# A change to a kernel

A Trainium2 kernel in raw Bass. Each change is traced through the code before it is run; then its result is given, and at the end why.

## The inputs

From the reference program:

~~~python
D_MODEL = 1024
BATCH = 1
SEQ = 512
DEPTH = 1
CHUNK = 64
EPS = 1e-6
GMLP_BLOCK = 128
GMLP_GROUPS = 4
GMLP_GROUP_DIM = 128
GMLP_WIDTH = GMLP_GROUPS * GMLP_GROUP_DIM
HG_HEADS = 8
HG_DK = 128
HG_DV = D_MODEL // HG_HEADS
HG_WIDTH = HG_HEADS * HG_DK
HG_VWIDTH = HG_HEADS * HG_DV
N_BRANCH = 2
D_FF = 4 * D_MODEL
IN_SPLITS = (GMLP_WIDTH, GMLP_WIDTH, HG_WIDTH, HG_WIDTH, HG_VWIDTH, HG_VWIDTH, D_MODEL, D_MODEL)
IN_COLS = sum(IN_SPLITS)
DEPTH_2 = 2
N_EVEN = (DEPTH_2 + 1) // 2
N_ODD = DEPTH_2 // 2
D_FF_2 = 2816
N_MOD = 9
ATT_HEADS = 4
ATT_QK_DIM = 64
ATT_V_DIM = 2 * ATT_QK_DIM
QK_COLS = ATT_HEADS * 2 * ATT_QK_DIM
ATT_WIDTH = ATT_HEADS * ATT_V_DIM
Q_BLOCK = 128
POOL_WINDOWS = (2, 4, 8, 16)
POOL_GROUPS = len(POOL_WINDOWS)
POOL_WIDTH = D_MODEL // 2
POOL_GROUP_DIM = POOL_WIDTH // POOL_GROUPS
AB_IN_WIDTH = 2 * QK_COLS + ATT_WIDTH + POOL_WIDTH
MIX_WIDTH = ATT_WIDTH + POOL_WIDTH
CONV_WIDTH = D_MODEL
CONV_K = 3
_drawn_inputs = setup_inputs
def setup_inputs(seed=0):
    out = dict(first_inputs(seed))
    for name, value in second_inputs(seed + 1).items():
        if name != "x":
            out[name + "_2"] = value
    return out
def setup_inputs(seed=0):
    import zlib
    import numpy as np
    out = dict(_drawn_inputs(seed))
    spreads = {}
    factors = {'gmlp_ln_g': 2.988,
     'gmlp_ln_b': 7.623,
     'hg_norm_g': 2.676,
     'qk_norm_g_2': 8.0,
     'lambda_q1_2': 64.0,
     'lambda_k1_2': 200.0,
     'lambda_q2_2': 4.299,
     'lambda_k2_2': 2.82,
     'subln_g_2': 2.913}
    for name, (base, spread) in spreads.items():
        noise = np.random.default_rng([zlib.crc32(name.encode()), seed]).standard_normal(out[name].shape)
        drawn = base * np.exp(spread * noise) if base else spread * noise
        out[name] = __import__('jax').numpy.asarray(drawn.astype(out[name].dtype))
    for name, factor in factors.items():
        out[name] = (out[name] * factor).astype(out[name].dtype)
    return out
~~~

## The kernel

This version passes the check below. Parts that the changes do not touch are left out, as marked.

~~~python
from contextlib import ExitStack
import concourse.bass as bass
from concourse import mybir
F32 = mybir.dt.float32
F32R = mybir.dt.float32r
I32 = mybir.dt.int32
U8 = mybir.dt.uint8
ALU = mybir.AluOpType
ACT = mybir.ActivationFunctionType
AX = mybir.AxisListType
ds = bass.ds
P = 128
EPS = 1e-6
class Steps:
    def __init__(self, sem, names, reps=1, base=0):
        self.sem, self.names, self.base, self.per = sem, list(names), base, len(names)
# ... lines 17 to 24 left out
    def after(self, name, i=0):
        k = self.base + self.place[name] + 1
        return k + i * self.per if isinstance(i, int) else i * self.per + k
    def before(self, i=0):
        return self.base + i * self.per if isinstance(i, int) else i * self.per + self.base
def at(reg, stride, const):
    return reg * stride + const
# ... lines 32 to 37 left out
):
    _, S, D = x.shape
    DK = D // P
    NT = S // P
    PAN = 2 * P
    UNIT = DK * PAN
    GW = gmlp_ln_g.shape[1]
    FF = w_ff1.shape[2]
    FFG = FF // D
    FF2 = ffn_wg_2.shape[3]
    PAIRS = D // PAN
# ... lines 49 to 57 left out
    U_HG = 0
    U_GM = U_HG + 4 * PAIRS
    U_MIX = U_GM + 4
    U_OUT = U_MIX + 4 * PAIRS
    U_FF = U_OUT + 4
    u = U_FF + 8 * FFG
    GROUPS = []
# ... lines 65 to 68 left out
    U_FFN = {}
    U_AB = U_ABO = U_C = U_CO = 0
    for l in range(2):
        for j in range(2):
            if j == 1:
                if l == 0:
                    U_AB, U_ABO, u = u, u + 8, u + 12
                else:
                    U_C, U_CO, u = u, u + 12, u + 16
# ... lines 78 to 80 left out
    U_END = u
    assert U_END % 2 == 0
    ctx = ExitStack()
    with ctx:
# ... lines 85 to 93 left out
        def sem(name):
            return ctx.enter_context(nc.semaphore(name))
        xT = sb("xT", [P, DK, S], F32)
        w_raw = sb("w_raw", [P, 2, UNIT], F32)
        w_hi = sb("w_hi", [P, 2, UNIT], F32R)
        w_lo = sb("w_lo", [P, 2, UNIT], F32R)
# ... lines 100 to 179 left out
        po = ctx.enter_context(nc.psum_tensor("po", [P, 2, 2, S], F32))
# ... lines 181 to 187 stand in the diff
        vec_landed = sem("vec_landed")
        consts_ready = sem("consts_ready")
# ... lines 190 to 212 left out
        NORMS = ["mix", "ffn", "final", "00", "01", "02", "10", "11", "12"]
        norm_act, norm_dve, norm_pe = {}, {}, {}
        ba = bd = 0
        for n, name in enumerate(NORMS):
            split = name != "final"
# ... lines 218 to 342 left out
        def taken(eng, un, banks=2):
            s = un % 2
            eng.wait_ge(out_taken[s], un - s + 2 + banks)
        def wait_x(eng, name, k):
            if name == "mix":
                eng.wait_ge(s_pre_dve, pre_dve.after(f"x{k}"))
            elif name == "00":
                eng.wait_ge(norm_dve["final"].sem, norm_dve["final"].after(f"x{k}"))
# ... lines 351 to 354 left out
        def _(sp):
# ... lines 356 to 372 left out
            def load(slot, free, src):
                if free is not None:
                    sp.wait_ge(lo_done, free)
# ... lines 376 to 389 left out
            with sp.Fori(1, PAIRS + 1) as i:
                for k, (w, o) in enumerate(((win, GA), (wua, 0), (win, GB), (wub, 0))):
                    load(k % 2, at(i, 8, 2 * (U_MIX + k - 4) - 2), w[:, :, ds(i * PAN + (o - PAN), PAN)])
            def square(w, u0, n=4):
                v = view(w)
                with sp.Fori(0, n // 2) as i:
                    for k in range(2):
                        load(k, at(i, 4, 2 * (u0 + k) - 2), v[:, :, ds(i * 2 * PAN + k * PAN, PAN)])
            square(w_out[0], U_OUT)
            wf1 = view(w_ff1[0])
            wf2 = w_ff2[0].rearrange("(g k p) n -> g p k n", p=P, k=DK)
            with sp.Fori(0, FFG) as g:
                for k in range(4):
                    load(k % 2, at(g, 16, 2 * (U_FF + k) - 2), wf1[:, :, ds(g * D + k * PAN, PAN)])
                for k in range(4):
                    load(k % 2, at(g, 16, 2 * (U_FF + 4 + k) - 2),
                         wf2[ds(g, 1), :, :, k * PAN:(k + 1) * PAN].rearrange("g p k n -> p (g k) n"))
            def ffn(l, j):
                vg, vu = view(ffn_wg_2[l, j]), view(ffn_wu_2[l, j])
                r0 = 0
                for g, n in enumerate(GROUPS):
                    u0 = U_FFN[l, j, g]
                    with sp.Fori(0, n // 2) as i:
                        load(0, at(i, 4, 2 * u0 - 2), vg[:, :, ds(i * PAN + r0, PAN)])
                        load(1, at(i, 4, 2 * u0), vu[:, :, ds(i * PAN + r0, PAN)])
                    square(ffn_wd_2[l, j, r0:r0 + n * P, :], u0 + n)
                    r0 += n * P
            ffn(0, 0)
            square(w_in_ab_2[0], U_AB, 8)
            square(w_out_ab_2[0], U_ABO)
            ffn(0, 1)
            ffn(1, 0)
            wc = view(w_in_c_2[0])
            with sp.Fori(1, PAIRS // 2 + 1) as i:
                for m in range(6):
                    o = (D, 2 * D, 0)[m % 3] + (m // 3) * PAN
                    load(m % 2, at(i, 12, 2 * (U_C + m - 6) - 2), wc[:, :, ds(i * 2 * PAN + (o - 2 * PAN), PAN)])
            square(w_out_c_2[0], U_CO)
            ffn(1, 1)
# ... lines 429 to 434 left out
        def _(pool):
            pool.memset(ones[:, :], 1.0).then_inc(consts_ready, 1)
            pool.memset(half_ones[:, :], 0.0).then_inc(consts_ready, 1)
            pool.memset(ident[:, :], 0.0).then_inc(consts_ready, 1)
            pool.memset(causal[:, :], 0.0).then_inc(consts_ready, 1)
            pool.wait_ge(consts_ready, 4)
            pool.affine_select(out=ident[:, :], in_=ident[:, :], compare_op=ALU.not_equal, fill=1.0, base=0,
                               pattern=[[-1, P]], channel_multiplier=1).then_inc(consts_ready, 1)
            pool.affine_select(out=causal[:, :], in_=causal[:, :], compare_op=ALU.is_ge, fill=-1e30, base=0,
                               pattern=[[-1, P]], channel_multiplier=1).then_inc(consts_ready, 1)
            for h in range(2):
                pool.wait_ge(consts_ready, 6 + h)
                pool.memset(half_ones[64 * h:64 * h + 64, 64 * h:64 * h + 64], 1.0).then_inc(consts_ready, 1)
            pool.wait_ge(consts_ready, 8)
            pool.iota(xor_i[:, :], pattern=[[0, P]], base=0, channel_multiplier=1).then_inc(consts_ready, 1)
            pool.iota(col_i[:, :], pattern=[[1, P]], base=0, channel_multiplier=0).then_inc(consts_ready, 1)
            pool.iota(dif_i[:, :], pattern=[[1, P]], base=0, channel_multiplier=-1).then_inc(consts_ready, 1)
# ... lines 452 to 471 stand in the diff
            for g, w in enumerate(WIN):
                src = pu[:, g, :]
                sh = 1
                for m in range(w.bit_length() - 1):
# ... lines 476 to 478 left out
                    elif g:
                        pool.wait_ge(s_win, win_pool.after(f"pf{g - 1}"))
                    else:
                        pool.wait_ge(s_a_act, at_act.after("rs3"))
                        taken(pool, U_AB + 3)
                        taken(pool, U_AB + 2)
# ... lines 485 to 492 left out
                    .then_inc(s_win, win_pool.one(f"pm{g}"))
# ... lines 494 to 500 stand in the diff
                pe.wait_ge(lo_done, at(un, 2, 1))
                pe.wait_ge(out_taken[slot], at(un, 1, 2 - slot))
                if wait_hi is not None:
                    for k in range(kc):
                        wait_hi(k)
                        if k == DK // 2:
                            pe.wait_ge(lo_done, at(un, 2, 2))
                        for b in range(2):
                            c = slice(k * PAN + b * P, k * PAN + (b + 1) * P)
                            pe.matmul(po[:, slot, b, :], w_hi[:, slot, c], hi[:, k, :], start=(k == 0), stop=False)
                            pe.matmul(po[:, slot, b, :], w_lo[:, slot, c], hi[:, k, :], start=False, stop=False)
                        wait_k(k)
                        for b in range(2):
                            c = slice(k * PAN + b * P, k * PAN + (b + 1) * P)
                            mm = pe.matmul(po[:, slot, b, :], w_hi[:, slot, c], lo[:, k, :],
# ... lines 516 to 522 left out
                if wait_k is None:
                    order = [(k, b) for b in range(2) for k in ks]
                for k, b in order:
                    if between is not None and (k, b) == (ks[0], 1):
                        between()
                    if wait_k is not None and b == 0:
                        wait_k(k)
                    if k >= DK // 2 and not half_seen:
                        half_seen = True
                        pe.wait_ge(lo_done, at(un, 2, 2))
                    wh = w_hi[:, slot, k * PAN + b * P:k * PAN + (b + 1) * P]
                    wl = w_lo[:, slot, k * PAN + b * P:k * PAN + (b + 1) * P]
# ... lines 535 to 540 left out
            def product_tokens(slot, un, wait_k=None, between=None):
                pe.wait_ge(lo_done, at(un, 2, 1))
                pe.wait_ge(out_taken[slot], at(un, 1, 2 - slot))
                o = po[:, slot, :, :].rearrange("p b (t n) -> p (b t) n", n=PAN)
                for t in range(NT):
                    if between is not None and t == NT // 2:
                        between()
                    for k in range(DK):
                        if wait_k is not None and t == 0:
                            wait_k(k)
                        if t == 0 and k == DK // 2:
                            pe.wait_ge(lo_done, at(un, 2, 2))
                        ah, al = a_hi[:, k, t * P:(t + 1) * P], a_lo[:, k, t * P:(t + 1) * P]
                        wh, wl = w_hi[:, slot, k * PAN:(k + 1) * PAN], w_lo[:, slot, k * PAN:(k + 1) * PAN]
# ... lines 555 to 570 left out
            pe.wait_ge(consts_ready, 14)
# ... lines 572 to 588 left out
            def sixteenth(slot, un, tokens, j):
                if j == 0:
                    pe.wait_ge(lo_done, at(un, 2, 2))
                    pe.wait_ge(out_taken[slot], at(un, 1, 2 - slot))
# ... lines 593 to 611 left out
            product(0, U_HG, DK, a_hi, a_lo, normed("mix"), wait_hi=normed_hi("mix"))
# ... lines 613 to 615 left out
            def pair(p, tokens):
# ... lines 617 to 622 left out
                for n, v in enumerate([LV] + list(range(LV))):
                    if v == LV:
                        pe.wait_ge(s_h_dve, hg_dve.before(p))
# ... lines 626 to 649 left out
                pe.wait_ge(out_taken[1], p * 4 + (U_HG + 6))
# ... lines 651 to 680 left out
            mm.then_inc(s_g_pe, gm_pe.one("mix"))
# ... lines 682 to 696 left out
            down(U_OUT, DK, lambda k: pe.wait_ge(s_m_dve, mix_dve.after("ml", k // 2)))
# ... lines 698 to 706 left out
            def hidden_group(g, first=False):
                u0 = g * 8 + U_FF
                for v in range(4):
                    product(v % 2, u0 + v, DK, a_hi, a_lo, normed("ffn") if first and v == 0 else None,
                            wait_hi=normed_hi("ffn") if first and v == 0 else None)
# ... lines 712 to 720 left out
            def ffn(l, j):
                name = f"{l}{2 * j}"
                norm_sum(name)
                if name == "00":
                    modulation(FFG - 1)
                for g, n in enumerate(GROUPS):
                    u0 = U_FFN[l, j, g]
                    with pe.Fori(0, n // 2) as i:
                        product(0, i * 2 + u0, DK, a_hi, a_lo, normed(name) if g == 0 else None,
                                wait_hi=normed_hi(name) if g == 0 else None)
                        product(1, i * 2 + u0 + 1, DK, a_hi, a_lo)
                    down(u0 + n, n, lambda k: pe.wait_ge(s_w_dve, ffn_dve[l, j, g].after("lo", k // 2)))
# ... lines 733 to 800 left out
            down(U_ABO, DK, lambda k: pe.wait_ge(s_a_dve, at_dve.after(f"pl{k - 4}" if k >= 4 else f"yl{k}")),
                 [4, 5, 6, 7, 0, 1, 2, 3])
            ffn(0, 1)
            ffn(1, 0)
            norm_sum("11")
            with pe.Fori(0, PAIRS // 2) as i:
# ... lines 807 to 809 left out
            down(U_CO, DK, lambda k: pe.wait_ge(s_c_dve, cv_dve.after(f"lo{k // 2}0")))
            ffn(1, 1)
            for t in range(NT):
                taken(pe, U_END - 1)
                taken(pe, U_END - 2)
# ... lines 815 to 821 left out
        def _(act):
            def done(un):
                act.wait_ge(chunk_done, at(un, 2, 2))
            def weight_hi(un, halves=(0, 1), s=0):
                for h in halves:
                    part = slice(h * UNIT // 2, (h + 1) * UNIT // 2)
                    if h == 0:
                        act.wait_ge(raw_landed[s], at(un - s, 8, 16))
                        if not (isinstance(un, int) and un < 2):
                            act.wait_ge(chunk_done, at(un, 2, -2))
                    act.activation(w_hi[:, s, part], w_raw[:, s, part], ACT.Copy).then_inc(hi_done, 1)
            def log_exp_table():
                act.preload_act_table_set("natural_log_exp_and_others")
            def norm(name, u0=None):
# ... lines 836 to 842 stand in the diff
                        act.wait_ge(nd.sem, nd.after(f"add{k - 2}"))
                    act.activation(sq[:, k % 2, :], xT[:, k, :], ACT.Square).then_inc(s_n_act, na.one(f"sq{k}"))
                if name == "mix":
                    weight_hi(0, s=0)
                act.wait_ge(s_n_pe, norm_pe[name].after("sum"))
                act.activation(rstd[:, :], pm[:, 0, :], ACT.Ln, bias=eps_col[:, :], scale=1.0 / D)\
                    .then_inc(s_n_act, na.one("ln"))
                act.wait_ge(s_n_act, na.after("ln"))
                act.activation(rstd[:, :], rstd[:, :], ACT.Exp, scale=-0.5).then_inc(s_n_act, na.one("rstd"))
                if name == "final":
                    weight_hi(u0 + 5, s=1)
                    return
                shift = norm_cols(name)[1]
                for k in range(DK):
                    act.wait_ge(nd.sem, nd.after(f"t{k}"))
                    act.activation(a_hi[:, k, :], nt[:, k % 2, :], ACT.Identity, bias=shift[:, k:k + 1])\
                        .then_inc(s_n_act, na.one(f"hi{k}"))
                    if k in (2, 4):
                        if name == "mix":
                            weight_hi(1, (k // 2 - 1,), s=1)
                        elif u0 is not None:
                            weight_hi(u0 + 5, (k // 2 - 1,), s=1)
# ... lines 865 to 868 left out
            norm("mix")
            def flat(buf):
                return buf.rearrange("p b n -> p (b n)")
            def evac(m, p):
                s = m % 2
                done(p * 4 + (U_HG + m))
# ... lines 875 to 880 left out
            def gate_step(p, step):
# ... lines 882 to 884 left out
                elif step == "l":
# ... lines 886 to 888 left out
                elif step == "eq":
                    done(p * 4 + (U_HG + 1))
                    act.activation(flat(sq[:, :, :]), flat(po[:, 1, :, :]), ACT.Exp, scale=-1.0)\
                        .then_inc(s_r_act, fr_act.one("eq"))
                elif step == "lq":
# ... lines 894 to 896 left out
                elif step == "rq":
# ... lines 898 to 900 left out
                elif step == "k":
                    act.wait_ge(s_r_dve, fr_dve.after("t", p))
                    act.activation(kk[:, :], ev[:, 0, :], ACT.Exp).then_inc(s_r_act, fr_act.one("k"))
                elif step == "qc":
                    act.wait_ge(out_taken[1], p * 4 + (U_HG + 4))
# ... lines 906 to 909 left out
            def output_gate_step(p, step):
                if step == "eo":
                    act.wait_ge(out_taken[0], p * 4 + (U_HG + 6))
# ... lines 913 to 1021 left out
            with act.Fori(0, PAIRS - 1) as p:
# ... lines 1023 to 1025 left out
            done(U_GM + 3)
            act.activation(gv[:, :, PAN:2 * PAN], po[:, 1, :, :].rearrange("p b (t n) -> p (b t) n", n=PAN), ACT.Gelu)\
                .then_inc(out_taken[1], 2)
            weight_hi(U_GM + 5, s=1)
# ... lines 1030 to 1040 left out
            with act.Fori(0, PAIRS) as i:
# ... lines 1042 to 1051 left out
            norm("ffn", U_OUT)
            def hidden_group(g, last=False):
# ... lines 1054 to 1060 left out
                for k in range(DK):
                    if k < 4:
                        un = g * 8 + U_FF + k
# ... lines 1064 to 1066 left out
                        weight_hi(un + 2, (0,), s=k % 2)
                        act.wait_ge(s_f_dve, ff_dve.after(f"hid{k}", g))
# ... lines 1069 to 1075 stand in the diff
            with act.Fori(0, FFG - 1) as g:
                hidden_group(g)
            hidden_group(FFG - 1, last=True)
            norm("final", U_FF + 8 * FFG - 4)
            def ffn(l, j, before):
                norm(f"{l}{2 * j}", before)
                for g, n in enumerate(GROUPS):
                    with act.Fori(0, n // 2) as i:
                        un = i * 2 + U_FFN[l, j, g]
                        done(un)
                        act.activation(ev[:, 0, :], po[:, 0, :, :].rearrange("p b n -> p (b n)"), ACT.Silu)\
                            .then_inc(out_taken[0], 2)
                        weight_hi(un + 2, s=0)
                        weight_hi(un + 3, (0,), s=1)
                        act.wait_ge(out_taken[1], un + 4)
                        act.activation(b_hi[:, ds(i * 2, 2), :].rearrange("p b n -> p (b n)"), hid[:, :], ACT.Copy)\
                            .then_inc(s_w_act, ffn_act[l, j, g].one("hi"))
                        weight_hi(un + 3, (1,), s=1)
                    if g + 1 < len(GROUPS):
                        for v in range(4):
                            weight_hi(U_FFN[l, j, g] + n + v + 2, s=v % 2)
                return U_FFN[l, j, len(GROUPS) - 1] + GROUPS[-1]
            ffn_out = ffn(0, 0, None)
            norm("01", ffn_out)
# ... lines 1100 to 1102 left out
            for v in range(4):
                done(U_AB + v)
# ... lines 1105 to 1113 left out
                weight_hi(U_AB + v + 2, s=v % 2)
            for v in range(2):
                done(U_AB + 4 + v)
# ... lines 1117 to 1119 left out
                weight_hi(U_AB + 6 + v, s=v)
            for v in range(2):
                done(U_AB + 6 + v)
                act.activation(pu[:, 2 * v:2 * v + 2, :].rearrange("p b n -> p (b n)"),
                               po[:, v, :, :].rearrange("p b n -> p (b n)"), ACT.Copy).then_inc(out_taken[v], 2)
                weight_hi(U_ABO + v, s=v)
# ... lines 1126 to 1172 left out
            ffn_out = ffn(0, 1, U_ABO)
            ffn_out = ffn(1, 0, ffn_out)
            norm("11", ffn_out)
# ... lines 1176 to 1186 left out
            ffn_out = ffn(1, 1, U_CO)
            for v in range(2):
                weight_hi(ffn_out + v + 2, s=v)
        @block.vector
# ... lines 1191 to 1196 stand in the diff
                    dve.wait_ge(s_n_act, na.after(f"sq{k}"))
                    if k == 0:
                        ins = dve.tensor_copy(ssq[:, :], sq[:, 0, :])
                    else:
# ... lines 1201 to 1207 stand in the diff
                if name == "final":
                    for k in range(DK):
                        dve.scalar_tensor_tensor(xT[:, k, :], xT[:, k, :], gain[:, k:k + 1], rstd[:, :],
# ... lines 1211 to 1216 stand in the diff
                        dve.wait_ge(nd.sem, nd.after(f"lo{k - 2}"))
                    dve.scalar_tensor_tensor(nt[:, k % 2, :], xT[:, k, :], gain[:, k:k + 1], rstd[:, :],
                                             ALU.mult, ALU.mult).then_inc(nd.sem, nd.one(f"t{k}"))
                def lo(k):
                    dve.wait_ge(s_n_act, na.after(f"hi{k}"))
                    dve.scalar_tensor_tensor(a_lo[:, k, :], nt[:, k % 2, :], shift[:, k:k + 1],
                                             a_hi[:, k, :].bitcast(F32), ALU.add, ALU.subtract)\
                        .then_inc(nd.sem, nd.one(f"lo{k}"))
                t(0)
# ... lines 1226 to 1233 stand in the diff
                    s = (u0 + v) % 2
                    dve.wait_ge(out_taken[s], u0 + v - s + 2)
                    for b in range(2):
                        dve.wait_ge(chunk_done, 2 * (u0 + v) + b + 1)
                        c = 2 * v + b
                        if gates is None:
                            ins = dve.tensor_tensor(xT[:, c, :], po[:, s, b, :], xT[:, c, :], ALU.add)
                        else:
# ... lines 1242 to 1247 stand in the diff
            for s in range(2):
# ... lines 1249 to 1262 left out
            for k in range(DK):
                dve.wait_ge(s_pre_pe, pre_pe.after(f"x{k}"))
                dve.tensor_copy(xT[:, k, :], pm[:, k % 4, :]).then_inc(s_pre_dve, pre_dve.one(f"x{k}"))
                if 1 <= k <= DK - 2:
# ... lines 1267 to 1272 stand in the diff
            dve.wait_ge(masks_ready, 2)
            for v in range(LV):
                h = HALVES[v]
                dve.scalar_tensor_tensor(level_mask[:, v, 0:P // 2].rearrange("p (b n) -> p b n", n=h),
                                         halves(xor_i[:, :], h)[:, :, h:2 * h], float(2 * h),
                                         halves(gt_f[:, :], h)[:, :, h:2 * h],
# ... lines 1279 to 1285 stand in the diff
            def decay(p, step):
                if step == "a":
                    dve.wait_ge(out_taken[0], p * 4 + (U_HG + 4))
# ... lines 1289 to 1292 left out
                dve.scalar_tensor_tensor(ev[:, 1, :], ev[:, 0, :], 0.0, hid[:, :], ALU.min, ALU.subtract)\
                    .then_inc(s_r_dve, fr_dve.one("lf"))
                dve.wait_ge(s_r_dve, fr_dve.after("lf", p))
                dve.tensor_tensor(ev[:, 0, :], ev[:, 1, :], ev[:, 0, :], ALU.subtract)\
# ... lines 1297 to 1311 left out
            def exponents(v, semaphore, steps):
                h = HALVES[v]
                c3, d3 = halves(cum[:, :], h), halves(de[:, v % 2, :], h)
                n = 2 * S // (2 * h)
                mid = c3[:, :, h - 1:h].to_broadcast([P, n, h])
                dve.tensor_tensor(d3[:, :, h:2 * h], c3[:, :, h:2 * h], mid, ALU.subtract)\
                    .then_inc(semaphore, steps.one(f"Dr{v}"))
                dve.tensor_tensor(d3[:, :, 0:h], mid, c3[:, :, 0:h], ALU.subtract)\
                    .then_inc(semaphore, steps.one(f"Dl{v}"))
            def pair(p, more):
# ... lines 1322 to 1336 left out
                for v in range(LV):
                    if v + 1 < LV:
# ... lines 1339 to 1344 stand in the diff
                    else:
# ... lines 1346 to 1348 left out
                    e3 = halves(de[:, v % 2, :], h)
                    dve.tensor_tensor(ql[:, v % 2, 0:S].rearrange("p (b n) -> p b n", n=h), e3[:, :, h:2 * h],
                                      halves(qq[:, :], h)[:, :, h:2 * h], ALU.mult)\
                        .then_inc(s_h_dve, hg_dve.one(f"Q{v}"))
                    scores_there(v - 1 if v else LV)
                    dve.tensor_tensor(halves(kl[:, v % 2, :], h)[:, :, 0:h], e3[:, :, 0:h],
                                      halves(kk[:, :], h)[:, :, 0:h], ALU.mult)\
                        .then_inc(s_h_dve, hg_dve.one(f"K{v}"))
                    keep(v - 1 if v else LV)
                    if v == 2 and more:
                        decay(p + 1, "a")
                    if v == 4 and more:
# ... lines 1361 to 1365 left out
                if more:
                    query(p + 1)
                for h in range(2):
# ... lines 1369 to 1371 left out
                    dve.tensor_tensor(kd[:, h, :].rearrange("p (t n) -> p t n", n=P),
# ... lines 1373 to 1378 stand in the diff
                for j in range(NT - 1):
# ... lines 1380 to 1383 left out
                if more:
                    sums(p + 1)
# ... lines 1386 to 1391 stand in the diff
                dve.wait_ge(s_h_dve, hg_dve.after("y1", p))
# ... lines 1393 to 1395 left out
                dve.tensor_tensor(flat(c_lo[:, ds(p * 2, 2), :]), hid[:, :],
# ... lines 1397 to 1407 stand in the diff
            dve.wait_ge(s_g_act, gm_act.after("ws"))
            dve.memset(ws_t[64:128, :, 0:64], 0.0).then_inc(s_g_dve, gm_dve.one("wz"))
            taken(dve, U_GM + 3)
            for t in range(NT):
                dve.bn_stats(bn[:, t, :], gv[:, t, :]).then_inc(s_g_dve, gm_dve.one(f"bn{t}"))
# ... lines 1413 to 1418 stand in the diff
                dve.tensor_scalar(gv[:, t, :], gv[:, t, :], mv[:, t, 0:1], mv[:, t, 1:2], ALU.subtract, ALU.mult)\
# ... lines 1420 to 1426 left out
            dve.wait_ge(s_g_pe, gm_pe.after("mix"))
            for g in range(4):
# ... lines 1429 to 1436 left out
                dve.tensor_tensor(d_lo[:, g, :], gy[:, g, :], d_hi[:, g, :].bitcast(F32), ALU.subtract)\
                    .then_inc(s_g_dve, gm_dve.one(f"dl{g}"))
# ... lines 1439 to 1444 stand in the diff
                    if v == 0:
# ... lines 1446 to 1459 stand in the diff
                for q in range(4):
                    dve.tensor_copy(quarter_cols[32 * q:32 * q + 32, r, 32 * r:32 * r + 32],
                                    ident[32 * q:32 * q + 32, 32 * q:32 * q + 32]).then_inc(masks_ready, 1)
            def add_ada(g, k, first=False, last=False):
                for l in range(2):
                    if last and k == DK - 1 and l:
                        add_squares("final", range(4))
                    dve.wait_ge(ada_landed[l], at(g, 16 * DK, 16 * (k + 1)))
# ... lines 1468 to 1476 left out
            def sum_quarters(g, l):
# ... lines 1478 to 1481 left out
                dve.wait_ge(s_f_pe, ff_pe.before(g))
# ... lines 1483 to 1489 left out
            def hidden_group(g, first=False, last=False):
# ... lines 1491 to 1494 left out
                for k in range(DK):
                    un = g * 8 + U_FF + k
                    s = k % 2
                    if k < 4:
                        dve.wait_ge(out_taken[s], un + (4 - s))
# ... lines 1500 to 1509 stand in the diff
                        for b in range(2):
# ... lines 1511 to 1518 stand in the diff
            with dve.Fori(1, FFG - 1) as g:
                hidden_group(g)
# ... lines 1521 to 1527 stand in the diff
            for l in range(2):
# ... lines 1529 to 1534 left out
                                      1.0 if j == 1 else 0.5, None, ALU.mult).then_inc(s_mods, mods.one(f"gate{l}{j}"))
# ... lines 1536 to 1562 stand in the diff
            dve.wait_ge(at_landed, 5 * 16)
            for m in range(2):
# ... lines 1565 to 1569 left out
            for v in range(4):
                s = v % 2
                dve.wait_ge(s_a_act, at_act.after(f"rs{v}"))
                for b in range(2):
                    c = 2 * v + b
                    g = C_QG + c // 4
# ... lines 1576 to 1581 stand in the diff
            dve.wait_ge(s_a_dve, at_dve.after("l2"))
# ... lines 1583 to 1619 left out
            def pooled_lo(g):
                dve.wait_ge(s_a_act, at_act.after(f"ph{g}"))
                dve.tensor_tensor(b_lo[:, 4 + g, :], nt[:, g % 2, :], b_hi[:, 4 + g, :].bitcast(F32), ALU.subtract)\
# ... lines 1623 to 1625 left out
            for k in ROUNDS:
# ... lines 1627 to 1645 left out
                if k - 3 in HEAD_END:
                    h = HEAD_END[k - 3]
                    dve.wait_ge(s_a_act, at_act.after(f"yh{h}"))
                    dve.tensor_tensor(b_lo[:, h, :], hid[:, 0:S], b_hi[:, h, :].bitcast(F32), ALU.subtract)\
                        .then_inc(s_a_dve, at_dve.one(f"yl{h}"))
                if k == len(TILES) + 2:
# ... lines 1652 to 1664 stand in the diff
                                  po[:, (u0 + 1) % 2, :, :], ALU.mult).then_inc(out_taken[(u0 + 1) % 2], 2)
                taken(dve, u0 + 1)
                for j in range(3):
                    for b in range(2):
# ... lines 1669 to 1671 left out
                        else:
                            dve.wait_ge(s_c_dve, cv_dve.after(f"y{j - 1}{it}{b}"))
# ... lines 1674 to 1679 stand in the diff
                                  ALU.mult).then_inc(out_taken[u0 % 2], 2)
                dve.wait_ge(s_c_act, cv_act.after("hi", it))
# ... lines 1682 to 1689 stand in the diff
                    dve.wait_ge(stored[t % 2], 16 * (t // 2))
# ... lines 1691 to 1717 left out
~~~

## The check

Each version is built for the chip and then run in the instruction-level simulator with its race detector on. The run must end, and the outputs must be finite and agree with the reference within bounds. A version can fail by a data race, a semaphore race, a deadlock, NaN or inf, wrong values, a read of memory that it has not written, or a refusal by the build. The simulator fills memory that was never written with NaN and refuses most reads of bytes that still belong to an earlier tile.

## Change 1, to the kernel above

~~~diff
--- before.py
+++ after.py
@@ -181,7 +181,7 @@
         pm = ctx.enter_context(nc.psum_tensor("pm", [P, 4, S], F32))
         raw_landed = [sem("raw_landed0"), sem("raw_landed1")]
         hi_done = sem("weight_hi_act")
-        lo_done = sem("weight_lo_pool")
+        lo_done = sem("weight_lo_dve")
         chunk_done = sem("chunk_done")
         out_taken = [sem("out_taken0"), sem("out_taken1")]
         x_landed = sem("x_landed")
@@ -452,20 +452,6 @@
             pool.memset(zero8[:, :], 0.0).then_inc(consts_ready, 1)
             pool.memset(eps_col[:, :], EPS).then_inc(consts_ready, 1)
             pool.memset(one_col[:, :], 1.0).then_inc(consts_ready, 1)
-            pool.wait_ge(consts_ready, 14)
-            def weight_lo(s, un):
-                for h in range(2):
-                    part = slice(h * UNIT // 2, (h + 1) * UNIT // 2)
-                    pool.wait_ge(hi_done, at(un, 2, h + 1))
-                    pool.tensor_tensor(w_lo[:, s, part], w_raw[:, s, part], w_hi[:, s, part].bitcast(F32),
-                                       ALU.subtract).then_inc(lo_done, 1)
-            def splits(u0, u1):
-                with pool.Fori(u0 // 2, u1 // 2) as i:
-                    weight_lo(0, i * 2)
-                    weight_lo(1, i * 2 + 1)
-            weight_lo(0, 0)
-            weight_lo(1, 1)
-            splits(2, U_ABO + 2)
             pool.wait_ge(s_a_dve, at_dve.after("inv"))
             taken(pool, U_AB + 6)
             taken(pool, U_AB + 7)
@@ -494,7 +480,6 @@
                 pool.wait_ge(s_win, win_pool.after(f"pm{g}"))
                 pool.tensor_tensor(pu[:, g, :], src, pu[:, g, :], ALU.subtract)\
                     .then_inc(s_win, win_pool.one(f"pf{g}"))
-            splits(U_ABO + 2, U_END)
         @block.tensor
         def _(pe):
             def product(slot, un, kc, hi, lo, wait_k=None, ks=None, between=None, wait_hi=None):
@@ -836,7 +821,7 @@
                 na, nd = norm_act[name], norm_dve[name]
                 log_exp_table()
                 for k in range(DK):
-                    if u0 is not None and k in (0, 2, 4):
+                    if u0 is not None and k in ((4,) if name == "final" else (0, 2, 4)):
                         weight_hi(u0 + 2 + k // 2, s=(k // 2) % 2)
                     wait_x(act, name, k)
                     if k >= 2:
@@ -1069,7 +1054,7 @@
                         act.activation(b_hi[:, 2 * k:2 * k + 2, :].rearrange("p b n -> p (b n)"), hid[:, :],
                                        ACT.Copy).then_inc(s_f_act, ff_act.one(f"hi{k}"))
                         weight_hi(un + 2, (1,), s=k % 2)
-                    elif not last:
+                    elif not last or k < 6:
                         weight_hi(g * 8 + (U_FF + 2 + k), s=k % 2)
                     if k + 2 < DK:
                         load_ada(k + 2)
@@ -1191,6 +1176,12 @@
         def _(dve):
             def done(un):
                 dve.wait_ge(chunk_done, at(un, 2, 2))
+            def weight_lo(un, halves=(0, 1), s=0):
+                for h in halves:
+                    part = slice(h * UNIT // 2, (h + 1) * UNIT // 2)
+                    dve.wait_ge(hi_done, at(un, 2, h + 1))
+                    dve.tensor_tensor(w_lo[:, s, part], w_raw[:, s, part], w_hi[:, s, part].bitcast(F32),
+                                      ALU.subtract).then_inc(lo_done, 1)
             def add_squares(name, chunks):
                 na, nd = norm_act[name], norm_dve[name]
                 for k in chunks:
@@ -1201,7 +1192,7 @@
                         dve.wait_ge(nd.sem, nd.after(f"add{k - 1}"))
                         ins = dve.tensor_tensor(ssq[:, :], ssq[:, :], sq[:, k % 2, :], ALU.add)
                     ins.then_inc(nd.sem, nd.one(f"add{k}"))
-            def norm(name):
+            def norm(name, u0=None):
                 na, nd = norm_act[name], norm_dve[name]
                 gain, shift = norm_cols(name)
                 dve.wait_ge(s_n_act, na.after("rstd"))
@@ -1211,6 +1202,7 @@
                                                  ALU.mult, ALU.mult).then_inc(nd.sem, nd.one(f"x{k}"))
                         if k >= 2:
                             add_squares("00", (k - 2,))
+                    weight_lo(u0 + 5, s=1)
                     return
                 def t(k):
                     if k >= 2:
@@ -1226,8 +1218,14 @@
                 for k in range(1, DK):
                     t(k)
                     lo(k - 1)
+                    if k == DK - 2 and u0 is not None:
+                        weight_lo(u0 + 5, (0,), s=1)
                 lo(DK - 1)
-            def residual(u0, gates=None, then=None):
+                if name == "mix":
+                    weight_lo(1, s=1)
+                elif u0 is not None:
+                    weight_lo(u0 + 5, (1,), s=1)
+            def residual(u0, gates=None, then=None, more=True):
                 for v in range(4):
                     if then is not None and v:
                         add_squares(then, (2 * v - 2, 2 * v - 1))
@@ -1242,6 +1240,8 @@
                             ins = dve.scalar_tensor_tensor(xT[:, c, :], po[:, s, b, :], gates[:, c:c + 1],
                                                            xT[:, c, :], ALU.mult, ALU.add)
                         ins.then_inc(out_taken[s], 1)
+                    if v < 2 or (more and (v == 2 or then is None)):
+                        weight_lo(u0 + v + 2, s=s)
             for s in (s_h_dve, s_m_dve, s_f_dve, s_w_dve, s_f_pe):
                 dve.sem_inc(s, 1)
             dve.sem_inc(s_ada, ada.base)
@@ -1267,6 +1267,8 @@
                     add_squares("mix", (k - 1,))
             def halves(buf, h):
                 return buf.rearrange("p (b n) -> p b n", n=2 * h)
+            weight_lo(0, s=0)
+            norm("mix")
             dve.wait_ge(consts_ready, 14)
             dve.tensor_tensor(xor_i[:, :], xor_i[:, :], col_i[:, :], ALU.bitwise_xor).then_inc(masks_ready, 1)
             dve.tensor_scalar(gt_f[:, :], dif_i[:, :], 0.0, None, ALU.is_gt).then_inc(masks_ready, 1)
@@ -1279,7 +1281,6 @@
                                          ALU.is_lt, ALU.mult).then_inc(masks_ready, 1)
             dve.tensor_scalar(level_mask[:, LV, :], dif_i[:, :], 0.0, None, ALU.is_equal).then_inc(masks_ready, 1)
             dve.memset(kl[:, :, :], 0.0).then_inc(masks_ready, 1)
-            norm("mix")
             dve.wait_ge(masks_ready, LV + 4)
             def flat(buf):
                 return buf.rearrange("p b n -> p (b n)")
@@ -1339,6 +1340,10 @@
                         if v >= 1:
                             dve.wait_ge(s_h_dve, hg_dve.after(f"K{v - 1}", p))
                         exponents(v + 1, s_h_dve, hg_dve)
+                    if v == 1:
+                        weight_lo(p * 4 + (U_HG + 5), s=1)
+                    if v == 3:
+                        weight_lo(p * 4 + (U_HG + 6), s=0)
                     h = HALVES[v]
                     if v == 0:
                         dve.wait_ge(s_r_act, fr_act.after("E0", p))
@@ -1373,6 +1378,7 @@
                                       c3[:, :, P - 1:P].to_broadcast([P, NT - 1, P]), c3, ALU.subtract)\
                         .then_inc(s_h_dve, hg_dve.one(f"kd{h}"))
                 keep(LV - 1)
+                weight_lo(p * 4 + (U_HG + 7), s=1)
                 dve.wait_ge(s_h_act, hg_act.after("ekd", p))
                 q3 = qq[:, :].rearrange("p (h n) -> p h n", h=2)
                 k3 = kk[:, :].rearrange("p (h n) -> p h n", h=2)
@@ -1386,6 +1392,7 @@
                     dve.wait_ge(s_h_pe, hg_pe.after("o", p))
                     clear_scores()
                     exponents(0, s_r_dve, fr_dve)
+                weight_lo(p * 4 + (U_HG + 8), s=0)
                 dve.wait_ge(s_h_act, hg_act.after("rso", p))
                 dve.scalar_tensor_tensor(hid[:, :], flat(pm[:, 0:2, :]), cols[:, C_HG:C_HG + 1], kl[:, 1, :],
                                          ALU.mult, ALU.mult).then_inc(s_h_dve, hg_dve.one("y1"))
@@ -1397,11 +1404,14 @@
                                   flat(c_hi[:, ds(p * 2, 2), :]).bitcast(F32),
                                   ALU.subtract).then_inc(s_h_dve, hg_dve.one("yl"))
             decay(0, "a")
+            weight_lo(2, s=0)
             decay(0, "lf")
             query(0)
+            weight_lo(3, s=1)
             sums(0)
             clear_scores()
             exponents(0, s_r_dve, fr_dve)
+            weight_lo(4, s=0)
             with dve.Fori(0, PAIRS - 1) as p:
                 pair(p, True)
             pair(PAIRS - 1, False)
@@ -1413,6 +1423,7 @@
             for t in range(NT):
                 dve.wait_ge(s_g_dve, gm_dve.after(f"bn{t}"))
                 dve.bn_aggr(mv[:, t, :], bn[:, t, :]).then_inc(s_g_dve, gm_dve.one(f"ag{t}"))
+            weight_lo(U_GM + 5, s=1)
             dve.wait_ge(s_g_act, gm_act.after("rs"))
             dve.wait_ge(gm_landed, 4 * 16)
             for t in range(NT):
@@ -1439,6 +1450,7 @@
             with dve.Fori(0, PAIRS) as i:
                 u0 = i * 4 + U_MIX
                 for v in range(2):
+                    weight_lo(u0 + (2 + 2 * v), s=0)
                     done(u0 + 2 * v + 1)
                     dve.wait_ge(out_taken[0], u0 + 2 * v + 4)
                     dst = hid[:, :] if v == 0 else ev[:, 1, :]
@@ -1446,14 +1458,17 @@
                         dve.wait_ge(s_m_dve, mix_dve.before(i))
                     dve.tensor_tensor(dst, ev[:, v, :], po[:, 1, :, :].rearrange("p b n -> p (b n)"), ALU.mult)\
                         .then_inc(out_taken[1], 2)
+                    if v == 0:
+                        weight_lo(u0 + 3, s=1)
                 dve.wait_ge(out_taken[1], u0 + 6)
                 dve.tensor_tensor(hid[:, :], hid[:, :], ev[:, 1, :], ALU.add).then_inc(s_m_dve, mix_dve.one("m"))
+                weight_lo(u0 + 5, s=1)
                 dve.wait_ge(s_m_act, mix_act.after("mh", i))
                 dve.tensor_tensor(b_lo[:, ds(i * 2, 2), :].rearrange("p b n -> p (b n)"), hid[:, :],
                                   b_hi[:, ds(i * 2, 2), :].rearrange("p b n -> p (b n)").bitcast(F32),
                                   ALU.subtract).then_inc(s_m_dve, mix_dve.one("ml"))
             residual(U_OUT, then="ffn")
-            norm("ffn")
+            norm("ffn", U_OUT)
             dve.memset(quarter_cols[:, :, :], 0.0).then_inc(masks_ready, 1)
             dve.wait_ge(masks_ready, LV + 5)
             for r in range(4):
@@ -1500,10 +1515,12 @@
                         dve.wait_ge(s_f_dve, ff_dve.after(f"lo{k - 1}", g) if k else ff_dve.before(g))
                         dve.tensor_tensor(hid[:, :], ev[:, s, :], ev[:, s, :], ALU.mult)\
                             .then_inc(s_f_dve, ff_dve.one(f"hid{k}"))
+                        weight_lo(un + 2, (0,), s=s)
                         dve.wait_ge(s_f_act, ff_act.after(f"hi{k}", g))
                         dve.tensor_tensor(b_lo[:, 2 * k:2 * k + 2, :].rearrange("p b n -> p (b n)"), hid[:, :],
                                           b_hi[:, 2 * k:2 * k + 2, :].rearrange("p b n -> p (b n)").bitcast(F32),
                                           ALU.subtract).then_inc(s_f_dve, ff_dve.one(f"lo{k}"))
+                        weight_lo(un + 2, (1,), s=s)
                     else:
                         done(un)
                         dve.wait_ge(out_taken[s], un + (2 - s))
@@ -1511,8 +1528,12 @@
                             c = 2 * (k - 4) + b
                             dve.tensor_tensor(xT[:, c, :], po[:, s, b, :], xT[:, c, :], ALU.add)\
                                 .then_inc(out_taken[s], 1)
+                        if not last or k < DK - 2:
+                            weight_lo(un + 2, s=s)
                     if k + 1 < DK:
                         add_ada(g, k + 1, last=last)
+                    if last and k == DK - 2:
+                        weight_lo(un + 2, s=s)
                     if k == 2 and not first:
                         add_bias(g - 1)
             hidden_group(0, first=True)
@@ -1521,7 +1542,7 @@
             hidden_group(FFG - 1, last=True)
             add_squares("final", (4, 5))
             sum_quarters(FFG - 1, 0)
-            norm("final")
+            norm("final", U_FF + 8 * FFG - 4)
             sum_quarters(FFG - 1, 1)
             add_bias(FFG - 1)
             dve.wait_ge(s_asum, asum.end)
@@ -1536,27 +1557,32 @@
             dve.tensor_scalar(small[:, 5:6], cols[:, C_SUB:C_SUB + 1], 1.0 - LAM_INIT, None, ALU.mult)\
                 .then_inc(s_mods, mods.one("sub8"))
             dve.wait_ge(s_mods, mods.end)
-            def ffn(l, j):
-                norm(f"{l}{2 * j}")
+            def ffn(l, j, before):
+                norm(f"{l}{2 * j}", before)
                 for g, n in enumerate(GROUPS):
                     fd, fa = ffn_dve[l, j, g], ffn_act[l, j, g]
                     with dve.Fori(0, n // 2) as i:
                         un = i * 2 + U_FFN[l, j, g]
+                        weight_lo(un + 2, s=0)
                         done(un + 1)
                         dve.wait_ge(out_taken[0], un + 4)
                         dve.wait_ge(s_w_dve, fd.before(i))
                         dve.tensor_tensor(hid[:, :], ev[:, 0, :], po[:, 1, :, :].rearrange("p b n -> p (b n)"),
                                           ALU.mult).then_inc(out_taken[1], 2)
+                        weight_lo(un + 3, (0,), s=1)
                         dve.wait_ge(s_w_act, fa.after("hi", i))
                         dve.tensor_tensor(b_lo[:, ds(i * 2, 2), :].rearrange("p b n -> p (b n)"), hid[:, :],
                                           b_hi[:, ds(i * 2, 2), :].rearrange("p b n -> p (b n)").bitcast(F32),
                                           ALU.subtract).then_inc(s_w_dve, fd.one("lo"))
-                    last = g == len(GROUPS) - 1 and (l, j) != (1, 1)
+                        weight_lo(un + 3, (1,), s=1)
+                    last = g == len(GROUPS) - 1
                     residual(U_FFN[l, j, g] + n, gate[:, 3 * l + 2 * j, :],
-                             {(0, 0): "01", (0, 1): "10", (1, 0): "11"}[l, j] if last else None)
+                             {(0, 0): "01", (0, 1): "10", (1, 0): "11"}[l, j] if last and (l, j) != (1, 1) else None,
+                             more=not last or (l, j) != (1, 1))
+                return U_FFN[l, j, len(GROUPS) - 1] + GROUPS[-1]
             dve.wait_ge(norm_dve["final"].sem, norm_dve["final"].end)
-            ffn(0, 0)
-            norm("01")
+            ffn_out = ffn(0, 0, None)
+            norm("01", ffn_out)
             for k in range(15):
                 ins = dve.memset(small[:, 16 + k:17 + k], 1.0 / (k + 1))
             ins.then_inc(s_a_dve, at_dve.one("inv"))
@@ -1576,6 +1602,9 @@
                     dve.scalar_tensor_tensor(qk[:, c, :], po[:, s, b, :], cols[:, g:g + 1],
                                              ev[:, s, b * S:(b + 1) * S], ALU.mult, ALU.mult)\
                         .then_inc(out_taken[s], 1)
+                weight_lo(U_AB + v + 2, s=s)
+            for v in range(4):
+                weight_lo(U_AB + 6 + v, s=v % 2)
             dve.wait_ge(s_a_act, at_act.after("lam"))
             dve.tensor_tensor(small[:, 4:5], small[:, 3:4], small[:, 2:3], ALU.subtract)\
                 .then_inc(s_a_dve, at_dve.one("l2"))
@@ -1652,13 +1681,14 @@
                     pooled_lo(2)
                     pooled_lo(3)
             residual(U_ABO, gate[:, 1, :], "02")
-            ffn(0, 1)
-            ffn(1, 0)
-            norm("11")
+            ffn_out = ffn(0, 1, U_ABO)
+            ffn_out = ffn(1, 0, ffn_out)
+            norm("11", ffn_out)
             dve.memset(cv[:, :, 0:2], 0.0).then_inc(s_c_dve, cv_dve.one("z"))
             dve.wait_ge(s_c_dve, cv_dve.after("z"))
             for it in range(PAIRS):
                 u0 = U_C + 3 * it
+                weight_lo(u0 + 2, s=u0 % 2)
                 done(u0 + 1)
                 taken(dve, u0)
                 dve.tensor_tensor(cv[:, :, 2:S + 2], ev[:, it % 2, :].rearrange("p (b n) -> p b n", b=2),
@@ -1674,6 +1704,7 @@
                             ins = dve.scalar_tensor_tensor(cy[:, b, :], cv[:, b, j:S + j], wcol, cy[:, b, :],
                                                            ALU.mult, ALU.add)
                         ins.then_inc(s_c_dve, cv_dve.one(f"y{j}{it}{b}"))
+                weight_lo(u0 + 3, s=(u0 + 1) % 2)
                 done(u0 + 2)
                 dve.wait_ge(s_c_dve, cv_dve.after(f"y2{it}1"))
                 dve.tensor_tensor(hid[:, :].rearrange("p (b n) -> p b n", b=2), cy[:, :, :], po[:, u0 % 2, :, :],
@@ -1682,8 +1713,9 @@
                 dve.tensor_tensor(b_lo[:, 2 * it:2 * it + 2, :].rearrange("p b n -> p (b n)"), hid[:, :],
                                   b_hi[:, 2 * it:2 * it + 2, :].rearrange("p b n -> p (b n)").bitcast(F32),
                                   ALU.subtract).then_inc(s_c_dve, cv_dve.one(f"lo{it}0"))
+                weight_lo(u0 + 4, s=u0 % 2)
             residual(U_CO, gate[:, 4, :], "12")
-            ffn(1, 1)
+            ffn(1, 1, U_CO)
             for t in range(NT):
                 dve.wait_ge(s_o_pe, out_pe.after(f"t{t}"))
                 if t >= 2:
~~~

### Trace

1. The hunks in order.
   - `lo_done` gets another semaphore name.
   - Pool loses `wait_ge(consts_ready, 14)`, `weight_lo`, and both `splits`.
   - ACT `norm("final")` issues hi at k=4 only. The last ACT hidden group now issues hi at k=4 and 5.
   - DVE gains `weight_lo` (reads `w_raw`, `w_hi`; writes `w_lo`; increments `lo_done`).
   - DVE `norm` takes `u0` and gains lo calls. `residual` gains lo calls and `more`.
   - `norm("mix")` moves ahead of the mask building.
   - Lo calls are added to the HG pairs, GMLP, mix, hidden groups, ffn, AB and conv.

2. Numbering. PAIRS=4 and FFG=4, so U_HG=0, U_GM=16, U_MIX=20, U_OUT=36, U_FF=40, and the first ffn starts at 72. `lo_done` is a bare count, and PE waits `at(un, 2, 1)` and `at(un, 2, 2)`. Does DVE issue every unit once and in order?
   - Start: 0, then 1 (end of `norm("mix")`), then 2, 3, 4.
   - Pair p: 4p+5, 4p+6, 4p+7, 4p+8. p=0 gives 5 to 8; p=3 gives 17 to 20. `U_GM + 5` is 21.
   - Mix: i=0 gives 22, 23, 24, 25; i=3 gives 34 to 37.
   - `residual(36, then="ffn")`: v=0,1,2 give 38, 39, 40, and v=3 is skipped because `then` is set. `norm("ffn", 36)` gives both halves of 41.
   - Hidden groups: g=0 gives 42 to 49. g=3 gives 66 to 69 for k<4, 70 and 71 at k=4,5, and 72 at k=6 through `if last and k == DK - 2`. k=7 gives none. `norm("final", 68)` gives 73.

   No unit is missing so far.

3. The rest of the count. ffn(0,0) starts at 72, and `norm("00", None)` adds none. The loop gives un+2, un+3, starting at 74. For n units from U it reaches U+n+1. A middle `residual(u0)` has `then` None and gives u0+2 to u0+5; the next group starts at u0+4 and its first lo is u0+6. A last residual gives u0+2 to u0+4, and the following norm gives u0+5.
   - AB: U_AB=u0+4, so U_AB+2 to +5, then +6 to +9, the last two being U_ABO and U_ABO+1. Residual and `norm("02", U_ABO)` give +2 to +5.
   - Conv: it=0 gives U_C+2, 3, 4; it=3 gives U_C+11 to 13, that is up to U_CO+1. Slot `u0 % 2` matches u0+2 and u0+4, and `(u0 + 1) % 2` matches u0+3.
   - ffn(1,1): `more` is False in the last group, so u0+2 and u0+3, which are U_END-2 and U_END-1.

   The series is complete, with each slot equal to the unit's parity.

4. ACT's `hi_done` series after its two edits. The last hidden group issues g*8+U_FF+2+k at k=4,5: 70 and 71. `norm("final", 68)` issues u0+2+2=72 at k=4, then 73 after `rstd`. Previously 70, 71, 72 all came in that norm, so the series is unchanged in order.

5. Can `w_lo[s]` be overwritten while PE still reads unit un-2? `weight_lo(un)` waits `hi_done` ≥ 2un+1. ACT's half 0 of un waits `chunk_done` ≥ 2un-2, which is 2(un-2)+2: unit un-2 finished. The chain PE → `chunk_done` → ACT → `hi_done` → DVE closes it. For `w_raw`, SP's `load` waits `lo_done` at 2un-2, still raised by the reader's completion.

6. Does a residual with `then` cycle with ACT's norm? DVE v=0 adds unit u0, then lo(u0+2); ACT issues hi(u0+2) at k=0 before any square. v=1 needs sq0, sq1 and then hi(u0+3), which ACT issues at k=2 ahead of its wait on add0. v=2 needs sq2 and sq3; ACT's k=3 needs add1, done at v=1. Then lo(u0+4) needs hi at ACT k=4, ahead of add2, and unit u0+2 done, whose lo was issued at v=0. v=3 needs sq4, sq5, after add2 and add3. No cycle. In the norm, hi(u0+5) halves follow ACT's `hi2` and `hi4`, while DVE asks after `lo5` and `lo7`.

7. The last hidden group: lo(72) stands at DVE k=6, before `done(71)`. Its hi waits `chunk_done` ≥ 142, unit 70 only, which DVE has already waited for. ACT must first pass sq0 to sq3, needing add0 and add1. `add_ada(g, 7, last=True)` runs `add_squares("final", range(4))` before this lo. Had the lo preceded `add_ada`, ACT at k=2 would have stuck; the order in the diff avoids that. `load_ada(7)` is issued at ACT k=5, after hi(71), which needs unit 69 only. Closed.

8. Hidden k<4 and the ffn loop. DVE writes `hid`, then lo half 0, then waits ACT's `hi`, then lo half 1. ACT issues hi half 0, waits `hid`, writes `b_hi`, then hi half 1. The interleave agrees. In ffn, `weight_lo(un + 2)` precedes `done(un + 1)`; ACT's hi(un+2) follows only `done(un)` and the Silu. Also free of a cycle.

9. HG pairs. lo(4p+6) at v=3 needs unit 4p+4 finished. At v=2 `decay(p + 1, "a")` already waits `out_taken[0]` ≥ 4p+8, that unit taken, so for p<3 nothing new is demanded of PE there. lo(4p+7) needs unit 4p+5, after `query(p + 1)`. ACT's hi placement within a pair (lines 913 to 1021) is left out, so lo(4p+5), lo(4p+8) and all of p=3 are not fully testable.

10. Mix, AB, conv. Mix: lo(u0+5) follows `m`, so ACT may place its hi on either side of `mh`. AB: ACT issues hi(U_AB+v+2) after the rows DVE waits for, then +6, +7, U_ABO, U_ABO+1 in printed order before DVE asks for `lam`. Conv: lo(u0+2) needs unit u0; lo(u0+4) follows the wait on ACT's `hi`. ACT lines 1176 to 1186 are left out.

11. `norm("mix")` ahead of `wait_ge(consts_ready, 14)`: it reads `xT`, `rstd`, columns and `a_hi`, and writes `nt` and `a_lo`. Masks use `xor_i`, `col_i`, `dif_i`, `gt_f`, `level_mask`, `kl`. lo(0) precedes it; ACT's hi(0) follows its square loop, whose add5 DVE has already issued. The declarations are left out, but no printed line shows an overlap.

12. Pool's removed waits: `at_dve.after("inv")` comes from DVE after its own consts_ready 14, so pool's constants stay ordered. `taken(pool, U_AB + 6)` and `U_AB + 7` imply that ACT wrote `pu`. The subtraction is legal on DVE: all operands are SBUF tiles with the same start partition.

13. Forecast: a pass. The riskiest access is `weight_lo(72)` inside the last hidden group, closed by `add_squares("final", range(4))` running before it. The remaining risk is a deadlock at ACT's unseen hi placements in the pair and conv loops.

Verdict before the run: it passes the check (chance of passing: 77 in 100).

### Result

The version passed the check. It also gave the right result on a Trainium2 chip.

## Why change 1 passed

A near version deadlocked:

~~~text
DeadlockException: Deadlock detected!
simulate(): machine quiescent with 32 timeline(s) still parked — deadlock:
  Core 0: DVE waits for ACT, ACT waits for DVE.
  The program has branches, so an instruction said to be still to come may never run.
  Core 0: DVE is stuck at I-12060 (TensorTensor, kernel.py:1183): weight_hi_act (Sem102) is 144 and must be >= 145. ACT I-9394 (Activation, kerne
~~~

From that version to this one:

~~~diff
--- before.py
+++ after.py
@@ -1529,8 +1529,10 @@
                             dve.tensor_tensor(xT[:, c, :], po[:, s, b, :], xT[:, c, :], ALU.add)\
                                 .then_inc(out_taken[s], 1)
-                        if not last or k < DK - 1:
+                        if not last or k < DK - 2:
                             weight_lo(un + 2, s=s)
                     if k + 1 < DK:
                         add_ada(g, k + 1, last=last)
+                    if last and k == DK - 2:
+                        weight_lo(un + 2, s=s)
                     if k == 2 and not first:
                         add_bias(g - 1)
~~~

The change moves `weight_lo` onto DVE, so DVE can now wait for ACT's `hi_done` while ACT waits for DVE's adds. The tightest place is unit 72, in the last hidden group. In `norm("final", ...)`, ACT issues hi(72) only at k=4. Its squares from k=2 on wait for `nd.after(f"add{k - 2}")`, so add0 and add1 must come first. Those adds run in `add_ada`, under `if last and k == DK - 1 and l`, that is in `add_ada(g, 7, last=last)`.

At k=6, un is 70, and this version places `weight_lo(un + 2, s=s)` after that call, under `if last and k == DK - 2`. ACT can therefore reach k=4. Its hi(72) needs `chunk_done` 142, unit 70, which DVE's `done(un)` has already passed.

The near version's `k < DK - 1` put lo(72) before `add_ada`. The message fits: DVE is stuck in a TensorTensor with `weight_hi_act` at 144, needing 145. 144 is units 0 to 71 complete, and 145 is 2·72+1. The ACT side of the message is cut off; it is likely at k=2, waiting for add0.

The rule rests on the Trainium skill, page "PSUM — Partial Sum Buffer", which says that the ScalarE and VectorE queues are strict FIFO, so a wait must not stand ahead of the instruction that lets the other engine satisfy it. The message confirms the cycle.

The trace in hindsight. Step 7 decided it: it found a placement that would stick, and the near version's message shows that cycle. The unit series of steps 2 and 3 recounts correctly.

Step 8 leaves a wait out of "follows only `done(un)` and the Silu": hi(un+2) also waits `raw_landed`, whose load needs `lo_done` 2·un+2, unit un. Step 7's hi(71) "needs unit 69 only" omits the same wait: its load needs `lo_done` 140, lo(69), issued at k=3. Its "unit 70 only" for hi(72) omits it too: that load needs `lo_done` 142, lo(70), issued at k=4. None opens a cycle, since PE waits for that same lo count, `at(un, 2, 2)`, before it finishes the unit named.

Steps 9 and 10 left ACT's hi placement in the pair and conv loops open because lines are left out; the simulator pass settles that no deadlock occurred there, and the separate chip run gave the right result. Step 11 also rested on unprinted declarations.

To carry over. When work that waits on another engine's counter moves into a busy in-order queue, check for each moved wait which earlier instructions the other engine needs before it can raise that counter, above all in last iterations where a reduction step is placed specially.
